# A change to a kernel

A Trainium2 kernel in Tile. Each change is traced through the code before it is run; then its result is given, and at the end why.

## The inputs

From the reference program:

~~~python
D_MODEL = 1024
BATCH = 1
SEQ = 512
DEPTH = 1
CHUNK = 64
N_MEM = 256
HEAD_DIM = 64
D_MIX = D_MODEL
FOX_HEADS = D_MIX // 2 // HEAD_DIM
CHK_HEADS = D_MIX // 2 // HEAD_DIM
D_FOX = FOX_HEADS * HEAD_DIM
D_CHK = CHK_HEADS * HEAD_DIM
LEFT_CHUNKS = 8
BAND = (LEFT_CHUNKS + 1) * CHUNK
MAX_REL = 128
N_REL = 2 * MAX_REL + 1
Q_BLOCK = 128
MEM_HEADS = 4
MEM_HEAD_DIM = D_MODEL // MEM_HEADS
D_FF = 4 * D_MODEL
EPS = 1e-6
D_IN = 3 * D_FOX + FOX_HEADS + 3 * D_CHK
D_MIX_2 = D_MODEL
ATT_HEADS = 8
ATT_KV_HEADS = 2
ATT_HEAD_DIM = 64
WINDOW = 128
ATT_BLOCK = 128
GLA_HEADS = 4
GLA_DK = 64
GLA_DV = 128
GLA_GATE_RANK = 16
GLA_TAU = 16.0
GLA_CHUNK = 64
PEER_HEADS = 8
PEER_QDIM = 256
N_KEYS = 128
N_EXPERTS = N_KEYS * N_KEYS
PEER_TOPK = 16
PEER_BLOCK = 128
NORM_EPS = 1e-6
ATT_Q_W = ATT_HEADS * ATT_HEAD_DIM
ATT_KV_W = ATT_KV_HEADS * ATT_HEAD_DIM
GLA_QK_W = GLA_HEADS * GLA_DK
GLA_V_W = GLA_HEADS * GLA_DV
IN_WIDTH = sum(IN_SIZES)
_drawn_inputs = setup_inputs
def setup_inputs(seed=0):
    out = dict(first_inputs(seed))
    for name, value in second_inputs(seed + 1).items():
        if name != "x":
            out[name + "_2"] = value
    return out
def setup_inputs(seed=0):
    import zlib
    import numpy as np
    out = dict(_drawn_inputs(seed))
    spreads = {}
    factors = {'b_ada_2': 6.126,
     'norm1_w_2': 8.0,
     'attn_sinks_2': 8.0,
     'gla_gate_bias_2': 8.0,
     'gla_norm_w_2': 8.0,
     'norm2_w_2': 8.0,
     'peer_wq_2': 7.655,
     'peer_subkeys_2': 7.643,
     'peer_u_2': 8.0,
     'peer_v_2': 7.606,
     'final_norm_w_2': 2.736}
    for name, (base, spread) in spreads.items():
        noise = np.random.default_rng([zlib.crc32(name.encode()), seed]).standard_normal(out[name].shape)
        drawn = base * np.exp(spread * noise) if base else spread * noise
        out[name] = __import__('jax').numpy.asarray(drawn.astype(out[name].dtype))
    for name, factor in factors.items():
        out[name] = (out[name] * factor).astype(out[name].dtype)
    return out
~~~

## The kernel

This version passes the check below. Parts that the changes do not touch are left out, as marked.

~~~python
from contextlib import ExitStack
import numpy as np
import concourse.bass as bass
import concourse.tile as tile
from concourse import mybir
from concourse.masks import make_identity
F32 = mybir.dt.float32
F32R = mybir.dt.float32r
BF = mybir.dt.bfloat16
I32 = mybir.dt.int32
U32 = mybir.dt.uint32
AF = mybir.ActivationFunctionType
OP = mybir.AluOpType
AX = mybir.AxisListType
PSUM = bass.MemoryType.PSUM
S = 512
D = 1024
NT = S // 128
BIG = 1e30
EPS = 1e-6
class Cols:
    def __init__(self, pool, nt, tag="hT"):
        self.hi = pool.tile([128, nt, 8, 128], F32R, name=tag + "hi")
        self.lo = pool.tile([128, nt, 8, 128], F32R, name=tag + "lo")
    def tile(self, t, k):
        return tuple(x[:, t, k, :] for x in (self.hi, self.lo))
    def span(self, t0, t1, k):
        return tuple(x[:, t0:t1, k, :] for x in (self.hi, self.lo))
class Net:
    def __init__(self, tc, a, out):
        self.tc, self.nc, self.a, self.out = tc, tc.nc, a, out
    BANKS = {"mm": 3, "lg": 2, "pt": 2, "pv": 1}
    def bank(self, tag="mm"):
        return self.psum.tile([128, 512], F32, name=tag, bufs=self.BANKS[tag])
    def pools(self, c, wide, raw, hl, side=None):
        P = lambda name, bufs: c.enter_context(self.tc.tile_pool(reuse_waits="tile", name=name, bufs=bufs, side=side))
        return wide, P("wraw", raw), P("whl", hl)
    def weights(self, src, sub=None):
# ... lines 39 to 41 left out
        raw = raw_p.tile([128, wide], F32, name="wraw")[:, :r * c]
        self.load = nc.sync.dma_start(raw, src.rearrange("p a b -> p (a b)"))
        hi = hl_p.tile([128, wide], F32R, name="whi")[:, :r * c]
        lo = hl_p.tile([128, wide], F32R, name="wlo")[:, :r * c]
# ... lines 46 to 50 left out
    def mm3(self, ps, w, x, start, stop):
        mm = self.nc.tensor.matmul
        mm(ps, w[0], x[0], start=start, stop=False)
        mm(ps, w[0], x[1], start=False, stop=False)
        mm(ps, w[1], x[0], start=False, stop=stop)
    def rsq(self, ms):
        nc = self.nc
        v = self.small.tile([128, 1], F32, name="rv")
        nc.gpsimd.tensor_scalar(v, ms[:, 0:1], EPS, ms[:, 1:2], op0=OP.add, op1=OP.add)
        y = self.small.tile([128, 1], F32, name="ry")
        nc.gpsimd.tensor_tensor(y, v, self.mhalf, op=OP.pow)
        return y
    def bcast_row(self, pool, src, n, name, eng=None, **kw):
        t = pool.tile([128, n], F32, name=name, **kw)
        (eng or self.nc.gpsimd).dma_start(t, bass.AP(tensor=src.tensor, offset=src.offset, ap=[[0, 128], [1, n]]))
        return t
    def square(self, x, ms):
        junk = self.small.tile([128, 512], BF, name="junk", bufs=2)
        self.nc.scalar.activation(junk, x, AF.Square, scale=D ** -0.5, accum_out=ms)
    def norm(self, xt, g, shift=None, out=None, then=None):
        nc = self.nc
        ms = self.small.tile([128, 2], F32, name="ms")
# ... lines 73 to 75 left out
        h = self.row.tile([128, D], F32, name="rowt") if out is None else out
# ... lines 77 to 84 left out
    def to_T(self, h, hT, t):
        nc = self.nc
        for half in range(2):
            pt = self.bank("pt").rearrange("p (a b) -> p a b", a=4)
            for i in range(4):
                d = half * 4 + i
                nc.tensor.transpose(pt[:, i, :], h[:, d * 128:(d + 1) * 128], self.ident)
            k = slice(half * 4, half * 4 + 4)
            nc.scalar.activation(hT.hi[:, t, k, :], pt, AF.Copy)
            nc.vector.tensor_sub(hT.lo[:, t, k, :], pt, hT.hi[:, t, k, :].bitcast(F32))
    def row_hl(self, hT, i, u):
        u = u.rearrange("p (t n) -> p t n", n=128)
        self.nc.scalar.activation(hT.hi[:, :, i, :], u, AF.Copy)
        self.nc.vector.tensor_sub(hT.lo[:, :, i, :], u, hT.hi[:, :, i, :].bitcast(F32))
    def proj_T(self, ws, x, nt, evacs, tags=("mm", "mm")):
        parts = len(ws)
        banks = [[self.bank(tags[n % len(tags)]) for _ in range(2)] for n in range(parts)]
# ... lines 102 to 112 left out
    def flush(self, keep=0):
        while len(self.put_off) > keep:
            self.put_off.pop(0)()
    def proj_rows(self, ws, x, nt, evac):
        for t in range(nt):
            ps = self.bank()
            for kc, w in enumerate(ws):
                n = w[0].shape[2]
                for kk in range(4):
                    k = kc * 4 + kk
                    self.mm3(ps[:, :n], x.tile(t, k), (w[0][:, kk, :], w[1][:, kk, :]), k == 0, k == 7)
            self.flush(1)
            evac(t, ps[:, :n])
    def post(self, ms, halves, xt):
        nc = self.nc
        r = self.rsq(ms)
        for i in range(2):
            sl = slice(i * 512, (i + 1) * 512)
            nc.vector.scalar_tensor_tensor(xt[:, sl], halves[i], r[:, 0:1], xt[:, sl], op0=OP.mult, op1=OP.add)
    def out_proj(self, src, hT, g, then):
        nc = self.nc
        w0 = [self.weights(src[0, 0]), self.weights(src[0, 1])]
        y0 = self.acc.tile([128, NT, 512], F32, name="y0")
        ms = self.small.tile([128, NT, 2], F32, name="msy", bufs=1)
        def first(t, ps):
            self.square(ps, ms[:, t, 0:1])
            nc.vector.tensor_mul(y0[:, t, :], ps, g[:, 0:512])
        self.proj_rows(w0, hT, NT, first)
        w1 = [self.weights(src[1, 0]), self.weights(src[1, 1])]
        def second(t, ps):
            self.square(ps, ms[:, t, 1:2])
            y = self.row.tile([128, D], F32, name="rowt")[:, 0:512]
            nc.vector.tensor_mul(y, ps, g[:, 512:])
            self.post(ms[:, t, :], (y0[:, t, :], y), self.x[:, t, :])
            then(t)
        self.proj_rows(w1, hT, NT, second)
    def softmax(self, p, w, negmax):
        nc = self.nc
        s = self.small.tile([128, 1], F32, name="sum")
        nc.scalar.activation(p, p, AF.Exp, bias=negmax, scale=-1.0, accum_out=s)
        r = self.small.tile([128, 1], F32, name="rsum")
        nc.vector.reciprocal(r, s)
        nc.vector.tensor_scalar(p, p, r[:, 0:1], None, op0=OP.mult)
    def p_T(self, ps, nb, pp):
        nc = self.nc
        pT = pp.tile([128, 8, 128], F32, name="pT", bufs=2)
        blocks = [p[:, n * 128:(n + 1) * 128] for p in ps for n in range(nb)]
        per = 4 if nb in (1, 2, 4) else 3
        for b0 in range(0, 2 * nb, per):
            group = blocks[b0:b0 + per]
            pt = self.bank("pt").rearrange("p (a b) -> p a b", a=4)
            for n, x in enumerate(group):
                nc.tensor.transpose(pt[:, n, :], x, self.ident)
            nc.scalar.activation(pT[:, b0:b0 + len(group), :], pt[:, 0:len(group), :], AF.Copy)
        return pT[:, 0:2 * nb, :].rearrange("p (j n) t -> p j n t", j=2)
    def attention_pair(self, q, k, v, i, addends, ps, pp):
        nc = self.nc
        rows = [slice(64 * j, 64 * j + 64) for j in range(2)]
        for t in range(NT):
# ... lines 172 to 176 left out
            for j in range(2):
                p = pp.tile([128, S], F32, name="p")
                nm = self.small.tile([128, 1], F32, name="nm")
# ... lines 180 to 188 left out
    def add_square(self, y, sqs, n, pool):
        sq = pool.tile([128, S], F32, name="ysq", bufs=3)
        self.nc.scalar.activation(sq, y, AF.Square)
        if n in (0, 3):
            sqs.append(sq)
        else:
            self.nc.gpsimd.tensor_add(sqs[0], sqs[0], sq)
    def norm_yT(self, ys, sqs, g):
        nc = self.nc
        ms = self.bank("lg")
        for n, sq in enumerate(sqs):
            nc.tensor.matmul(ms, self.ones, sq, start=n == 0, stop=n == 1)
        r = self.neg_rsq(ms, 1.0 / 512)
        for n, y in enumerate(ys):
            nc.vector.scalar_tensor_tensor(y, y, g[:, n:n + 1], r, op0=OP.mult, op1=OP.mult)
    def mixer(self, hT):
        nc, a = self.nc, self.a
        with ExitStack() as c:
            big = c.enter_context(self.tc.tile_pool(reuse_waits="tile", name="mixbig", bufs=1))
            qkp = c.enter_context(self.tc.tile_pool(reuse_waits="tile", name="mixqk", bufs=4))
            pp = c.enter_context(self.tc.tile_pool(reuse_waits="tile", name="mixp", bufs=6))
            qk = {}
            v = {}
            def evac(name, ch):
                def f(m, ps):
                    n = name if name[1] == "q" else "k"
                    t = qk[name, ch * 2 + m] = qkp.tile([128, S], F32, name=n, bufs=5 if n == "k" else 4)
                    nc.scalar.activation(t, ps, AF.Copy, scale=-0.125 if name[1] == "q" else 1.0)
                return f
            def q_k(name, ch):
                w = self.weights(a["w_in_qk"][["fq", "fk", "cq", "ck"].index(name) * 2 + ch])
                self.proj_T([w], hT, NT, [evac(name, ch)])
            def val(name, i):
                v[name] = big.tile([128, NT, 512], F32, name=name)
                ws = [self.weights(a["w_in_v"][i, 0]), self.weights(a["w_in_v"][i, 1])]
                self.proj_rows(ws, hT, NT, lambda t, ps: nc.scalar.activation(v[name][:, t, :], ps, AF.Copy))
# ... lines 225 to 228 left out
            ct = big.tile([128, NT, 8], F32, name="ct")
            cs = big.tile([8, S], F32, name="cs")
# ... lines 231 to 234 left out
            gy = big.tile([128, 32], F32, name="gy")[:, 0:8]
# ... lines 236 to 238 left out
            def fox(i):
                def addend(h):
                    cb = self.bcast_row(pp, cs_d[h:h + 1, :], S, "hb", bufs=4)
                    def f(t, w):
                        b = pp.tile([128, S], F32, name="cbias", bufs=4)
                        nc.vector.tensor_scalar(b[:, :w], cb[:, :w], ct[:, t, h:h + 1], None, op0=OP.add)
                        nc.gpsimd.affine_select(out=b[:, w - 128:w], in_=b[:, w - 128:w], pattern=[[-1, 128]],
                                                compare_op=OP.is_ge, fill=BIG, base=0, channel_multiplier=1)
                        return b[:, :w]
                    return f
# ... lines 249 to 253 left out
            def chk(i):
                def addend(h):
                    b = pp.tile([128, S], F32, name="hb", bufs=4)
                    nc.gpsimd.dma_start(b, a["rel"][h])
                    nc.vector.tensor_scalar(b, b, -1.0, None, op0=OP.mult)
                    nc.gpsimd.memset(b[0:64, 448:512], BIG)
                    return lambda t, w: b[:, S - w:]
                ps = self.bank("pv")
                self.attention_pair(qk["cq", i], qk["ck", i], v["cv"], i, [addend(2 * i + j) for j in range(2)],
                                    ps, pp)
                nc.vector.tensor_copy(qk["cq", i], ps)
                self.add_square(qk["cq", i], sqs, i, pp)
# ... lines 266 to 284 left out
    def forget(self, hT, cs, ct):
        nc, a = self.nc, self.a
        pool = self.row
        tile8 = lambda n, dt=F32: pool.tile([128, 8, 128], dt, name="rowt")
        wfr = self.small.tile([128, 8, 8], F32, name="wfr", bufs=1)
# ... lines 290 to 296 left out
        ps = self.bank()
        for k in range(8):
            self.mm3(ps.rearrange("p (t n) -> p t n", n=128), (wf[0][:, k, :], wf[1][:, k, :]), hT.span(0, NT, k), k == 0, k == 7)
        bf = self.small.tile([8, 1], F32, name="bf", bufs=1)
        nc.gpsimd.dma_start(bf, a["b_fgt"].rearrange("o h -> h o"))
        zz = pool.tile([8, 2, S], F32, name="rowt")
# ... lines 303 to 305 left out
        one = self.small.tile([8, 1], F32, name="one8", bufs=1)
        nc.vector.memset(one, 1.0)
        nc.vector.tensor_tensor_scan(cs, one.to_broadcast([8, S]), z, 0.0, op0=OP.mult, op1=OP.add)
# ... lines 309 to 312 left out
    def logsig(self, e, z):
        nc = self.nc
        nc.scalar.activation(e, z, AF.Abs)
        nc.scalar.activation(e, e, AF.Exp, scale=-1.0)
        nc.vector.tensor_scalar(e, e, 1.0, None, op0=OP.add)
        nc.scalar.activation(e, e, AF.Ln)
        nc.vector.scalar_tensor_tensor(z, z, 0.0, e, op0=OP.min, op1=OP.subtract)
    def mem_kv(self, mk_d, mv_d, between):
        nc, a = self.nc, self.a
        g = self.bcast_row(self.gain, a["g_mem_kv"], D, "gain", nc.sync)
        with ExitStack() as c:
            mp = c.enter_context(self.tc.tile_pool(reuse_waits="tile", name="memT", bufs=1))
            mT = Cols(mp, 2, tag="mT")
            for t in range(2):
                m = self.row.tile([128, D], F32, name="rowt")
                nc.sync.dma_start(m, a["mem"][0, t * 128:(t + 1) * 128, :])
                self.to_T(self.norm(m, g, None, m), mT, t)
            mk = mp.tile([128, 8, 256], F32, name="mk")
            mv = mp.tile([128, 2, D], F32, name="mv")
            def evac(ch):
                return lambda m, ps: nc.scalar.activation(mk[:, ch * 2 + m, :], ps, AF.Copy)
# ... lines 334 to 342 left out
    def mem_attention(self, hT, mk, mv):
        nc, a = self.nc, self.a
        with ExitStack() as c:
            big = c.enter_context(self.tc.tile_pool(reuse_waits="tile", name="memq", bufs=1))
            pp = c.enter_context(self.tc.tile_pool(reuse_waits="tile", name="memp", bufs=6))
            ptp = c.enter_context(self.tc.tile_pool(reuse_waits="tile", name="mempt", bufs=2))
            mq = big.tile([128, 8, S], F32, name="mq")
            def evac(ch):
                return lambda m, ps: nc.scalar.activation(mq[:, ch * 2 + m, :], ps, AF.Copy, scale=-1.0 / 16)
# ... lines 352 to 355 left out
            for h in range(4):
                pT = ptp.tile([128, 2, S], F32, name="mpT")
                for t in range(NT):
# ... lines 359 to 362 left out
                    nm = self.small.tile([128, 1], F32, name="nm")
                    nc.vector.tensor_reduce(nm, lg[:, 0:256], axis=AX.X, op=OP.min)
                    p = pp.tile([128, 256], F32, name="mp")
                    s = self.small.tile([128, 1], F32, name="sum")
                    nc.scalar.activation(p, lg[:, 0:256], AF.Exp, bias=nm[:, 0:1], scale=-1.0, accum_out=s)
                    r = self.small.tile([128, 1], F32, name="rsum")
# ... lines 369 to 381 left out
    def feed_forward(self, hT, g, side, then):
        nc, a = self.nc, self.a
        with ExitStack() as c:
            rp = c.enter_context(self.tc.tile_pool(reuse_waits="tile", name="ffr", bufs=2))
            tp = c.enter_context(self.tc.tile_pool(reuse_waits="tile", name="fft", bufs=3))
            ap = c.enter_context(self.tc.tile_pool(reuse_waits="tile", name="ffacc", bufs=1))
            y = ap.tile([128, NT, D], F32, name="ffy")
            ms = self.small.tile([128, NT, 2], F32, name="msy", bufs=1)
            for gr in range(8):
                r = (rp.tile([128, 4, S], F32R, name="rhi"), rp.tile([128, 4, S], F32R, name="rlo"))
                def evac(ch):
                    def f(m, ps):
                        u = tp.tile([128, S], F32, name="ffu")
                        nc.scalar.activation(u, ps, AF.Relu)
                        nc.scalar.activation(u, u, AF.Square)
                        nc.scalar.activation(r[0][:, ch * 2 + m, :], u, AF.Copy)
                        nc.vector.tensor_sub(r[1][:, ch * 2 + m, :], u, r[0][:, ch * 2 + m, :].bitcast(F32))
                    return f
# ... lines 400 to 432 left out
    def modulation(self, mod, pool):
        nc, a = self.nc, self.a
        cs = pool.tile([128, 16], F32, name="cs")[:, 0:8]
        nc.gpsimd.dma_start(cs, a["c_2"].rearrange("o (k p) -> p (o k)", p=128))
        e = pool.tile([128, 16], F32, name="silu")[:, 0:8]
        nc.scalar.activation(e, cs, AF.Exp, scale=-1.0)
        nc.vector.tensor_scalar(e, e, 1.0, None, op0=OP.add)
        nc.vector.reciprocal(e, e)
        nc.vector.tensor_mul(cs, cs, e)
        for n in range(6):
            acc = pool.tile([128, D], F32, name="macc")
            for q in range(4):
                w = pool.tile([128, 2048], F32, name="wada")
                nc.sync.dma_start(w, a["w_ada_2"][n, q])
                for kk in range(2):
                    k = 2 * q + kk
                    wk = w[:, kk * D:(kk + 1) * D]
                    if k == 0:
                        nc.vector.tensor_scalar(acc, wk, cs[:, 0:1], None, op0=OP.mult)
                    else:
                        nc.vector.scalar_tensor_tensor(acc, wk, cs[:, k:k + 1], acc, op0=OP.mult, op1=OP.add)
                if q < 3:
                    yield
            hi = self.row.tile([128, D], F32R, name="rowt")
            nc.scalar.activation(hi, acc, AF.Copy)
            lo = self.row.tile([128, D], F32R, name="rowt")
            nc.gpsimd.tensor_sub(lo, acc, hi.bitcast(F32))
            b = self.row.tile([1, D], F32, name="rowt")
            nc.gpsimd.dma_start(b, a["b_ada_2"][:, n * D:(n + 1) * D])
            for half in range(2):
                sl = slice(half * 512, (half + 1) * 512)
                ps = self.bank("pv")
                nc.tensor.matmul(ps, self.ones_r, hi[:, sl], start=True, stop=False)
                nc.tensor.matmul(ps, self.ones_r, lo[:, sl], start=False, stop=True)
                nc.vector.tensor_add(b[:, sl], ps[0:1, :], b[:, sl])
            nc.gpsimd.dma_start(mod[n:n + 1, :], b)
            yield
    def mod_row(self, mod, n, pool=None):
        return self.bcast_row(pool or self.gain, mod[n:n + 1, :], D, "gain")
    def gla(self, qT, kT, b, v, gnw, outs, big, pp):
        nc = self.nc
        for i in range(2):
            att = pp.tile([128, 2, NT, 128], F32, name="att", bufs=1)
            bi = b[:, i, :]
            for lev in range(-1, 7):
                if lev < 0:
                    ql, kl = qT[i], kT[i]
                else:
                    m = 1 << lev
                    e = pp.tile([128, S], F32, name="ge")
                    bv = bi.rearrange("p (n w) -> p n w", w=2 * m)
                    ev = e.rearrange("p (n w) -> p n w", w=2 * m)
                    nc.gpsimd.tensor_sub(ev, bv, bv[:, :, m - 1:m].to_broadcast([128, S // (2 * m), 2 * m]))
                    nc.scalar.activation(e, e, AF.Abs)
                    nc.scalar.activation(e, e, AF.Exp, scale=-1.0)
                    ql = pp.tile([128, S], F32, name="gql")
                    nc.vector.tensor_mul(ql, qT[i], e)
                    kl = pp.tile([128, S], F32, name="gkl")
                    nc.gpsimd.tensor_mul(kl, kT[i], e)
                pss = [self.bank("mm").rearrange("p (a b) -> p a b", a=NT) for _ in range(2)]
                for t in range(NT):
                    c = slice(t * 128, (t + 1) * 128)
                    for j in range(2):
                        r = slice(64 * j, 64 * j + 64)
                        nc.tensor.matmul(pss[j][:, t, :], kl[r, c], ql[r, c], start=True, stop=True)
                for j, ps in enumerate(pss):
                    if lev < 0:
                        nc.vector.tensor_mul(att[:, j], ps, self.ident[:, None, :].to_broadcast([128, NT, 128]))
                    else:
                        nc.vector.copy_predicated(
                            att[:, j], self.levmask[:, lev:lev + 1, :].to_broadcast([128, NT, 128]), ps)
                yield
            qb = pp.tile([128, S], F32, name="gql")
            nc.scalar.activation(qb, bi, AF.Exp)
            last = bi.rearrange("p (t w) -> p t w", w=128)[:, :, 127:128]
            dec = self.small.tile([128, NT], F32, name="dec", bufs=2)
            nc.scalar.activation(dec[:, :, None], last, AF.Exp)
            nc.vector.tensor_mul(qb, qb, qT[i])
            kd = pp.tile([128, S], F32, name="gkl")
            nc.vector.tensor_sub(kd.rearrange("p (t w) -> p t w", w=128), last.to_broadcast([128, NT, 128]),
                                 bi.rearrange("p (t w) -> p t w", w=128))
            nc.scalar.activation(kd, kd, AF.Exp)
            nc.gpsimd.tensor_mul(kd, kd, kT[i])
            states = pp.tile([128, NT, 128], F32, name="gst", bufs=1)
            kdT = pp.tile([128, NT - 1, 128], F32, name="ge")
            pt = self.bank("pt").rearrange("p (a b) -> p a b", a=4)
            for t in range(NT - 1):
                nc.tensor.transpose(pt[:, t, :], kd[:, t * 128:(t + 1) * 128], self.ident)
            nc.scalar.activation(kdT, pt[:, 0:NT - 1, :], AF.Copy)
            for t in range(NT - 1):
                ps = self.bank("pt")
                nc.tensor.matmul(ps[:, 0:256], kdT[:, t, :], v[:, t, 128 + i * 256:128 + (i + 1) * 256],
                                 start=True, stop=True)
                for j in range(2):
                    r = slice(64 * j, 64 * j + 64)
                    src = ps[r, j * 128:(j + 1) * 128]
                    if t == 0:
                        nc.vector.tensor_copy(states[r, 1, :], src)
                    else:
                        nc.vector.scalar_tensor_tensor(states[r, t + 1, :], states[r, t, :], dec[r, t:t + 1], src,
                                                       op0=OP.mult, op1=OP.add)
            for j in range(2):
                h = 2 * i + j
                r = slice(64 * j, 64 * j + 64)
                ps = self.bank("pv")
                for t in range(NT):
                    c = slice(t * 128, (t + 1) * 128)
                    if t:
                        nc.tensor.matmul(ps[:, c], states[r, t, :], qb[r, c], start=True, stop=False)
                    nc.tensor.matmul(ps[:, c], v[:, t, 128 + h * 128:128 + (h + 1) * 128], att[:, j, t, :],
                                     start=t == 0, stop=True)
                o = big.tile([128, S], F32, name=f"g{'qk'[j]}{i}")
                nc.scalar.activation(o, ps, AF.Copy)
                sq = pp.tile([128, S], F32, name="gkl")
                nc.scalar.activation(sq, o, AF.Square)
                ms = self.bank("lg")
                nc.tensor.matmul(ms, self.ones, sq, start=True, stop=True)
                nc.vector.scalar_tensor_tensor(o, o, gnw[:, 0:1], self.neg_rsq(ms, 1.0 / 128), op0=OP.mult, op1=OP.mult)
                outs.append(o)
                yield
    def silu_times(self, o, g, pp):
        nc = self.nc
        e = pp.tile([128, S], F32, name="ge")
        nc.scalar.activation(e, g, AF.Exp)
        nc.gpsimd.tensor_mul(o, o, g)
        nc.scalar.activation(e, e, AF.Ln, bias=self.one[:, 0:1])
        nc.scalar.activation(e, e, AF.Exp, scale=-1.0)
        nc.vector.tensor_mul(o, o, e)
    def neg_rsq(self, ms, scale):
        nc = self.nc
        vy = self.row.tile([128, 2, S], F32, name="rowt")
        v, y = vy[:, 0, :], vy[:, 1, :]
        nc.scalar.activation(y, ms, AF.Ln, bias=self.eps[:, 0:1], scale=scale)
        nc.scalar.activation(y, y, AF.Exp, scale=-0.5)
        nc.scalar.activation(v, y, AF.Square, scale=(0.5 * scale) ** 0.5)
        nc.vector.scalar_tensor_tensor(v, ms, EPS / scale, v, op0=OP.add, op1=OP.mult)
        nc.vector.scalar_tensor_tensor(y, v, -1.5, y, op0=OP.add, op1=OP.mult)
        return y
    def window(self, heads, qT, kT, v, sink, nsink, pp):
        nc = self.nc
        rows = [slice(64 * j, 64 * j + 64) for j in range(2)]
        for i in heads:
            ps = self.bank("pv")
            for t in range(NT):
                nb = min(t + 1, 2)
                w = nb * 128
                c = slice(t * 128, (t + 1) * 128)
                lgs = [self.bank("lg") for _ in range(2)]
                for j in range(2):
                    nc.tensor.matmul(lgs[j][:, :w], qT[i][rows[j], c], kT[rows[j], (t + 1) * 128 - w:(t + 1) * 128],
                                     start=True, stop=True)
                pt = self.bank("pt").rearrange("p (a b) -> p a b", a=4)
                for j in range(2):
                    h = i + 4 * j
                    p = pp.tile([128, 256], F32, name="wp", bufs=3)
                    mx = self.small.tile([128, 1], F32, name="mx")
                    nc.vector.tensor_tensor_reduce(p[:, :w], lgs[j][:, :w], self.wmask[:, 256 - w:], 1.0, 3e38,
                                                   OP.add, OP.min, mx)
                    nm = self.small.tile([128, 1], F32, name="nm")
                    nc.vector.tensor_scalar(nm, mx, nsink[:, h:h + 1], None, op0=OP.min)
                    s = self.small.tile([128, 1], F32, name="sum")
                    nc.scalar.activation(p[:, :w], p[:, :w], AF.Exp, bias=nm[:, 0:1], scale=-1.0, accum_out=s)
                    es = self.small.tile([128, 1], F32, name="es")
                    nc.scalar.activation(es, sink[:, h:h + 1], AF.Exp, bias=nm[:, 0:1])
                    nc.vector.tensor_add(s, s, es)
                    nc.vector.reciprocal(s, s)
                    nc.vector.tensor_scalar(p[:, :w], p[:, :w], s[:, 0:1], None, op0=OP.mult)
                    for n in range(nb):
                        nc.tensor.transpose(pt[:, j * nb + n, :], p[:, n * 128:(n + 1) * 128], self.ident)
                pT = pp.tile([128, 4, 128], F32, name="wpT")
                nc.scalar.activation(pT[:, 0:2 * nb, :], pt[:, 0:2 * nb, :], AF.Copy)
                for n in range(nb):
                    for j in range(2):
                        nc.tensor.matmul(ps[rows[j], c], v[:, t + 1 - nb + n, j * 64:j * 64 + 64], pT[:, j * nb + n, :],
                                         start=n == 0, stop=n == nb - 1)
                if t == NT - 1:
                    nc.scalar.activation(qT[i], ps, AF.Copy)
                yield
    def mixer2(self, hT):
        nc, a = self.nc, self.a
        with ExitStack() as c:
            big = c.enter_context(self.tc.tile_pool(reuse_waits="tile", name="m2big", bufs=1))
            pp = c.enter_context(self.tc.tile_pool(reuse_waits="tile", name="m2p", bufs=2))
            self.levmask = big.tile([128, 7, 128], U32, name="levmask")
            nc.gpsimd.dma_start(self.levmask, self.levmask_d)
            self.window_mask(big)
            kT = big.tile([128, S], F32, name="akT")
            lru = self.row.tile([16, S + 256], F32, name="rowt")
            lr, up = lru[:, 0:S], lru[:, S:]
            nc.gpsimd.dma_start(up, a["gla_gate_up_2"][0])
            gb = big.tile([128, 2], F32, name="gb")
            nc.gpsimd.dma_start(gb, a["gla_gate_bias_2"].rearrange("o (i p) -> p (o i)", p=128))
            sink = big.tile([128, 24], F32, name="sink")[:, 0:8]
# ... lines 626 to 628 left out
            def keep(names, scale=1.0):
                def evac(m, ps):
                    t = tiles[names[m]] = big.tile([128, S], F32, name=names[m])
                    nc.scalar.activation(t, ps, AF.Copy, scale=scale)
                return evac
            def proj(ch, *args):
                self.proj_T([self.weights(a["w_in_qk_2"][ch])], hT, NT, [keep(*args)])
            def k_lr(m, ps):
                if m == 0:
                    nc.scalar.activation(kT, ps, AF.Copy)
                else:
                    nc.scalar.activation(lr, ps[0:16, :], AF.Copy)
# ... lines 641 to 643 left out
            z = big.tile([128, 2, S], F32, name="b")
            scr = self.row.tile([128, 2, S], F32, name="rowt")
# ... lines 646 to 651 left out
            reset = self.row.tile([128, NT, 128], F32, name="rowt")
# ... lines 653 to 657 left out
            v = big.tile([128, NT, 640], F32, name="v2")
# ... lines 659 to 662 left out
            T = lambda p, n: [tiles[f"{p}{i}"] for i in range(n)]
            nsink = big.tile([128, 24], F32, name="nsink")[:, 0:8]
            nc.vector.tensor_scalar(nsink, sink, -1.0, None, op0=OP.mult)
            gnw = big.tile([128, 1], F32, name="gnw")
# ... lines 667 to 688 left out
    def level_masks(self, out):
        nc = self.nc
        it = self.row.tile([128, 8, 128], I32, name="rowt")
# ... lines 692 to 695 left out
        ft = self.row.tile([128, 8, 128], F32, name="rowt")
# ... lines 697 to 700 left out
        ge = self.row.tile([128, 8, 128], F32, name="rowt")
        for lev in range(8):
            nc.vector.tensor_scalar(ge[:, lev, :], x, float(1 << lev), None, op0=OP.is_ge)
        mask = self.row.tile([128, 8, 128], U32, name="rowt")
        nc.vector.tensor_sub(mask[:, 0:7, :], ge[:, 0:7, :], ge[:, 1:8, :])
        nc.gpsimd.dma_start(out, mask[:, 0:7, :])
    def window_mask(self, pool):
        nc = self.nc
        self.wmask = pool.tile([128, 256], F32, name="wmask")
        nc.gpsimd.memset(self.wmask, 0.0)
        nc.gpsimd.affine_select(out=self.wmask[:, 0:128], in_=self.wmask[:, 0:128], pattern=[[1, 128]],
                                compare_op=OP.is_gt, fill=BIG, base=0, channel_multiplier=-1)
        nc.gpsimd.affine_select(out=self.wmask[:, 128:256], in_=self.wmask[:, 128:256], pattern=[[-1, 128]],
                                compare_op=OP.is_ge, fill=BIG, base=0, channel_multiplier=1)
    def top16(self, x, v, ix, pp, n):
        nc = self.nc
        nc.vector.max(v[:, 0:8], x)
        nc.vector.max_index(ix[:, 0:8], v[:, 0:8], x)
        y = pp.tile([128, n], F32, name=f"rest{n}")
        nc.vector.match_replace(y, v[:, 0:8], x, -3e38)
        nc.vector.max(v[:, 8:16], y)
        nc.vector.max_index(ix[:, 8:16], v[:, 8:16], y)
    def route(self, hT, psum, pk, sel, gates, fill):
        nc, a = self.nc, self.a
        sc0 = pk.tile([128, 16, 128], F32, name="sc0")
        with ExitStack() as c:
            big = c.enter_context(self.tc.tile_pool(reuse_waits="tile", name="rbig", bufs=1))
            pp = c.enter_context(self.tc.tile_pool(reuse_waits="tile", name="rp", bufs=2))
            n = NT - 1
            best = big.tile([128, n, 8, 16], F32, name="best")
            for h in range(8):
                v = pp.tile([128, n, 2, 16], F32, name="tv")
                ix = pp.tile([128, n, 2, 16], U32, name="ix")
                ws = [self.weights(a["peer_wq_2"][2 * h + two], nc.gpsimd) for two in range(2)]
                qs = [psum.tile([128, NT, 128], F32, name="q") for _ in range(2)]
# ... lines 736 to 740 left out
                for two in range(2):
                    m = 2 * h + two
                    skT = pp.tile([128, 128], F32, name="skT", bufs=4)
                    nc.gpsimd.dma_start(skT, a["peer_skT"][m])
                    qT = pp.tile([128, NT, 128], F32, name="qT")
                    nc.scalar.activation(qT, qs[two], AF.Copy)
                    ps = psum.tile([128, NT, 128], F32, name="sc")
                    for t in range(NT):
                        nc.tensor.matmul(ps[:, t, :], qT[:, t, :], skT, start=True, stop=True)
                    sc = pp.tile([128, n, 128], F32, name="sc")
# ... lines 751 to 758 left out
    def top_pairs(self, v, ix, n, best, sel, pp):
        nc = self.nc
        cand = pp.tile([128, n, 112], F32, name="cand")
# ... lines 762 to 765 left out
        pos = pp.tile([128, n, 16], U32, name="pos")
        for t in range(n):
            self.top16(cand[:, t, :], best[:, t, :], pos[:, t, :], pp, 112)
        u = pp.tile([128, 4, n, 16], U32, name="posu")
# ... lines 770 to 773 left out
        f = pp.tile([128, 5, n, 16], F32, name="posf")
        nc.vector.tensor_copy(f[:, 0:4], u)
        nc.vector.tensor_copy(f[:, 4], pos)
        ab = pp.tile([128, 2, n, 16], F32, name="posab")
# ... lines 778 to 780 left out
        ixf = pp.tile([128, n, 2, 16], BF, name="ixf")
        nc.vector.tensor_copy(ixf, ix)
        oh = pp.tile([128, 2, n * 16, 16], BF, name="oh")
# ... lines 784 to 790 left out
    def soften(self, best, gates, n):
        nc = self.nc
        g4 = gates.rearrange("p t (h k) -> p (t h) k", k=16)
        b4 = best.rearrange("p t h k -> p (t h) k")
        nc.vector.tensor_sub(g4, b4, b4[:, :, 0:1].to_broadcast([128, n * 8, 16]))
        nc.scalar.activation(g4, g4, AF.Exp)
        s = self.small.tile([128, n * 8], F32, name=f"gsum{n}", bufs=1)
        nc.vector.reduce_sum(s, g4, axis=AX.X)
        nc.vector.reciprocal(s, s)
        nc.vector.tensor_mul(g4, g4, s[:, :, None].to_broadcast([128, n * 8, 16]))
    def spread(self, sel, gates, psum, g, fill):
        nc = self.nc
        with ExitStack() as c:
            pp = c.enter_context(self.tc.tile_pool(reuse_waits="tile", name="sp", bufs=2))
            for t in range(1, NT):
                pt = psum.tile([128, 4, 128], F32, name="q")
# ... lines 807 to 809 left out
                st = pp.tile([128, 3, 128], F32, name="selT")
                nc.vector.tensor_copy(st, pt[:, 0:3, :])
                for b in range(8):
                    out = pp.tile([128, 128, 16], F32, name="gst")
                    for q in range(4):
                        c0 = b * 16 + q * 4
                        io = self.iotaf[:, None, :].to_broadcast([128, 4, 128])
                        oi = pp.tile([128, 4, 128], F32, name="oi", bufs=4)
# ... lines 818 to 820 left out
                        oj = pp.tile([128, 4, 128], F32, name="oj", bufs=4)
                        nc.vector.tensor_tensor(oj, st[:, 1, c0:c0 + 4, None].to_broadcast([128, 4, 128]), io,
                                                op=OP.is_equal)
                        ps = psum.tile([128, 4, 128], F32, name="g")
# ... lines 825 to 829 left out
    def sparse(self, h2, sc0, sel, gates, pp, rp, y):
        nc, a = self.nc, self.a
        best = rp.tile([128, 1, 8, 16], F32, name="best0", bufs=1)
        ei = []
        def tops():
            for h in range(8):
                v = rp.tile([128, 1, 2, 16], F32, name="tv")
                ix = rp.tile([128, 1, 2, 16], U32, name="ix")
# ... lines 838 to 842 left out
                e = rp.tile([128, 2, 16], F32, name="ef")
# ... lines 844 to 846 left out
                ei.append(rp.tile([128, 2, 16], I32, name="ei", bufs=8))
# ... lines 848 to 850 left out
        hid = rp.tile([128, 128], F32, name="hid", bufs=1)
        def rows_of(n, k):
            r = pp.tile([128, D], F32, name="rows")
            nc.gpsimd.indirect_dma_start(out=r, out_offset=None, in_=a["peer_v_2" if n else "peer_u_2"],
                                         in_offset=bass.IndirectOffsetOnAxis(ap=ei[k // 16][:, n, k % 16:k % 16 + 1],
                                                                             axis=0))
            return r
        for _ in range(6):
# ... lines 859 to 876 left out
    def peer(self, hT, h2d, x4d, mod):
        nc, a, tc = self.nc, self.a, self.tc
        DT = S - 128
        KEPT, EARLY = 8, 40
# ... lines 881 to 883 left out
        with ExitStack() as c:
            P = lambda name, bufs, **kw: c.enter_context(tc.tile_pool(reuse_waits="tile", name=name, bufs=bufs, **kw))
# ... lines 886 to 890 left out
            sel = keep.tile([128, NT, 2, 128], F32, name="sel")
            gates = keep.tile([128, NT, 128], F32, name="gates")
            y = keep.tile([128, D], F32, name="ysparse")
            h2t = keep.tile([128, D], F32, name="h2t")
# ... lines 895 to 899 left out
            def hid(limit=128):
# ... lines 901 to 906 left out
                ps = hid_ps.tile([128, DT], F32, name="hidT")
# ... lines 908 to 911 left out
                t = (kept_p if j < KEPT else away_p if aside else hs_p).tile([128, DT], F32, name="aside" if aside else "hs")
# ... lines 913 to 917 left out
            def early(n):
                for _ in range(n):
                    hid(EARLY)
            with ExitStack() as c2:
                psum = c2.enter_context(tc.tile_pool(reuse_waits="tile", name="rpsum", bufs=2, space=PSUM))
# ... lines 923 to 928 left out
            outs = [[outs_p.tile([128, 512], F32, name=f"o{t}{half}") for half in range(2)] for t in range(NT - 1)]
            c3 = c.enter_context(ExitStack())
            rows_p = c3.enter_context(tc.tile_pool(reuse_waits="tile", name="prows", bufs=5))
            r0 = c3.enter_context(tc.tile_pool(reuse_waits="tile", name="r0", bufs=2))
# ... lines 933 to 935 left out
            def load_g(n, parts):
                if n not in gjs:
                    gjs[n] = ga_p.tile([128, DT // 16, 8, 16], F32, name="gj", bufs=2)
                for q in parts:
                    b = slice(q * part, (q + 1) * part)
                    nc.sync.dma_start(gjs[n][:, b], g[b, :, n * 8:n * 8 + 8, :].rearrange("b i j t -> i b j t"))
            def back(p):
                if p < 128 and KEPT <= order[p] < EARLY:
                    i = order[p]
                    hs[i] = back_p.tile([128, DT], F32, name="back")
                    nc.sync.dma_start(hs[i], away[i - KEPT])
            def out(p):
# ... lines 948 to 957 left out
                ah = ga_p.tile([128, DT], F32R, name="ah")
                nc.scalar.activation(ah, x, AF.Copy)
                al = ga_p.tile([128, DT], F32R, name="al")
# ... lines 961 to 973 left out
            def step():
                nonlocal n_u, done
                n_u += 1
                with tc.issue_after(self.lo.ins):
                    while done < n_u * 7 // 5:
                        next(work, None)
                        done += 1
# ... lines 981 to 995 left out
            for t in range(NT):
                xt = fin.tile([128, D], F32, name="fx")
                nc.gpsimd.dma_start(xt, x4d[t])
                o = fin.tile([128, D], F32, name="fo", bufs=2)
# ... lines 1000 to 1004 left out
    def block2(self, mod, hT):
        nc, a, tc = self.nc, self.a, self.tc
        with ExitStack() as c:
            oT = self.mixer2(hT)
            accp = c.enter_context(tc.tile_pool(reuse_waits="tile", name="acc2", bufs=1))
            g1 = self.mod_row(mod, 2, accp)
            s2 = accp.tile([128, D], F32, name="scale2")
# ... lines 1012 to 1017 left out
            pad = self.ctx.enter_context(tc.tile_pool(reuse_waits="tile", name="pad", bufs=1, side="right"))
            pad.tile([128, 24], F32, name="pad")
# ... lines 1020 to 1023 left out
            def half(n):
                sl = slice(n * 512, (n + 1) * 512)
                def f(t, ps):
                    y = self.row.tile([128, D], F32, name="rowt")[:, 0:512]
                    nc.vector.tensor_mul(y, ps, g1[:, sl])
                    (nc.vector if n else nc.gpsimd).tensor_add(self.x[:, t, sl], self.x[:, t, sl], y)
                    if n:
                        fin(t)
                return f
            def fin(t):
                h = self.norm(self.x[:, t, :], s2, sh)
                self.put_off.append(lambda: self.to_T(h, hT, t))
                if t == 0:
                    nc.gpsimd.dma_start(h2d, h)
                nc.gpsimd.dma_start(x4d[t], self.x[:, t, :])
# ... lines 1039 to 1043 left out
    def build(self, ctx):
        tc, nc, a = self.tc, self.nc, self.a
        self.ctx, self.put_off = ctx, []
        P = lambda name, bufs, **kw: ctx.enter_context(tc.tile_pool(reuse_waits="tile", name=name, bufs=bufs, **kw))
        self.const = P("const", 1)
        self.small = P("small", 4)
        self.hT = Cols(P("hT", 1), NT)
        with ExitStack() as c:
            args = self.before_peer(c)
        self.peer(*args)
    def before_peer(self, ctx):
        tc, nc, a = self.tc, self.nc, self.a
        P = lambda name, bufs, **kw: ctx.enter_context(tc.tile_pool(reuse_waits="tile", name=name, bufs=bufs, **kw))
        self.psum = P("psum", 8, space=PSUM)
        self.row = P("row", 3)
# ... lines 1059 to 1061 left out
        self.ident = const.tile([128, 128], F32, name="ident")
        make_identity(nc, self.ident)
        ones = self.row.tile([128, 128], F32, name="rowt")
        nc.gpsimd.memset(ones, 1.0)
        self.ones_r = const.tile([128, 128], F32R, name="ones")
# ... lines 1067 to 1069 left out
        self.one = const.tile([128, 1], F32, name="one")
        nc.vector.memset(self.one, 1.0)
        self.eps = const.tile([128, 1], F32, name="eps")
        nc.vector.memset(self.eps, EPS)
        self.mhalf = const.tile([128, 1], F32, name="mhalf")
        nc.vector.memset(self.mhalf, -0.5)
        const.tile([128, 8], F32, name="pad")
        ii = self.row.tile([128, 128], I32, name="rowt")
        nc.gpsimd.iota(ii, pattern=[[1, 128]], base=0, channel_multiplier=0)
        self.iotaf = const.tile([128, 128], F32, name="iotaf")
        const.tile([128, 24], F32, name="pad2")
        nc.vector.tensor_copy(self.iotaf, ii)
        def gain(name):
            return self.bcast_row(self.gain, a[name], D, "gain")
        def normed(gname, hT):
            g = gain(gname)
            def then(t):
                h = self.norm(self.x[:, t, :], g)
                self.put_off.append(lambda: self.to_T(h, hT, t))
            return then
# ... lines 1090 to 1092 left out
        with tc.tile_pool(reuse_waits="tile", name="xin", bufs=4) as xin:
            def first():
                g = gain("g_mix_pre")
                for t in range(NT):
                    xt = xin.tile([128, D], F32, name="xin")
                    nc.sync.dma_start(xt, a["x"][0, t * 128:(t + 1) * 128, :])
                    self.to_T(self.norm(xt, g, None, xt), hT, t)
            self.mem_kv(mk_d, mv_d, first)
        yT = self.mixer(hT)
        self.x = P("x", 1).tile([128, NT, D], F32, name="x")
        nc.gpsimd.dma_start(self.x, a["x"][0].rearrange("(t p) d -> p t d", p=128))
        with ExitStack() as c1:
            keep = c1.enter_context(tc.tile_pool(reuse_waits="tile", name="b1keep", bufs=1))
            self.acc = c1.enter_context(tc.tile_pool(reuse_waits="tile", name="acc", bufs=1))
            mk = keep.tile([128, 8, 256], F32, name="mk")
            nc.gpsimd.dma_start(mk, mk_d)
            mv = keep.tile([128, 2, D], F32, name="mv")
# ... lines 1110 to 1116 left out
        with ExitStack() as c1:
            mp = c1.enter_context(tc.tile_pool(reuse_waits="tile", name="mod1", bufs=1))
            mod = tc.dram_tile([6, D], F32, name="mod")
            self.levmask_d = tc.dram_tile([128, 7, 128], U32, name="levmask_d")
            s1 = mp.tile([128, D], F32, name="scale1")
            sh = []
            def then(t):
                if t == 0:
                    n1 = self.row.tile([128, D], F32, name="rowt")
                    w = a["norm1_w_2"]
                    nc.gpsimd.dma_start(n1, bass.AP(tensor=w.tensor, offset=w.offset, ap=[[0, 128], [1, D]]))
                    nc.vector.scalar_tensor_tensor(s1, self.mod_row(mod, 1), 1.0, n1, op0=OP.add, op1=OP.mult)
                    sh.append(self.mod_row(mod, 0))
                h = self.norm(self.x[:, t, :], s1, sh[0])
                self.put_off.append(lambda: self.to_T(h, hT2, t))
            self.feed_forward(hT, gain("g_ff_post"), self.modulation(mod, mp), then)
        return (*self.block2(mod, hT2), mod)
def stat(w):
    n = w.shape[1]
    return np.ascontiguousarray(w.reshape(8, 128, n // 256, 256).transpose(2, 1, 0, 3))
def rows(w):
    n = w.shape[1]
    return np.ascontiguousarray(w.reshape(2, 4, 128, n // 512, 512).transpose(3, 0, 2, 1, 4))
# ... lines 1140 to 1183 left out
def kernel(**inputs):
# ... lines 1185 to 1188 left out
    a = {n: nc.dram_tensor(n, v.shape, mybir.dt.from_np(v.dtype), kind="ExternalInput").ap()
         for n, v in arrays.items()}
    out = nc.dram_tensor("out", (1, S, D), F32, kind="ExternalOutput").ap()
# ... lines 1192 to 1197 left out
~~~

## The check

Each version is built for the chip and then run in the instruction-level simulator with its race detector on. The run must end, and the outputs must be finite and agree with the reference within bounds. A version can fail by a data race, a semaphore race, a deadlock, NaN or inf, wrong values, a read of memory that it has not written, or a refusal by the build. The simulator fills memory that was never written with NaN and refuses most reads of bytes that still belong to an earlier tile. Tile gives a tile its slot at its first write; tiles of one tag take their slots in the order in which the code first writes them, while other ready work may be reordered; a deadlock over slots is found when the kernel is built.

## Change 1, to the kernel above

~~~diff
--- before.py
+++ after.py
@@ -474,47 +474,54 @@
         for i in range(2):
             att = pp.tile([128, 2, NT, 128], F32, name="att", bufs=1)
             bi = b[:, i, :]
-            for lev in range(-1, 7):
-                if lev < 0:
-                    ql, kl = qT[i], kT[i]
-                else:
-                    m = 1 << lev
-                    e = pp.tile([128, S], F32, name="ge")
-                    bv = bi.rearrange("p (n w) -> p n w", w=2 * m)
-                    ev = e.rearrange("p (n w) -> p n w", w=2 * m)
-                    nc.gpsimd.tensor_sub(ev, bv, bv[:, :, m - 1:m].to_broadcast([128, S // (2 * m), 2 * m]))
-                    nc.scalar.activation(e, e, AF.Abs)
-                    nc.scalar.activation(e, e, AF.Exp, scale=-1.0)
-                    ql = pp.tile([128, S], F32, name="gql")
-                    nc.vector.tensor_mul(ql, qT[i], e)
-                    kl = pp.tile([128, S], F32, name="gkl")
-                    nc.gpsimd.tensor_mul(kl, kT[i], e)
-                pss = [self.bank("mm").rearrange("p (a b) -> p a b", a=NT) for _ in range(2)]
+            ps = [self.bank("mm").rearrange("p (a b) -> p a b", a=NT) for _ in range(2)]
+            for t in range(NT):
+                c = slice(t * 128, (t + 1) * 128)
+                for j in range(2):
+                    r = slice(64 * j, 64 * j + 64)
+                    nc.tensor.matmul(ps[j][:, t, :], kT[i][r, c], qT[i][r, c], start=True, stop=True)
+            for j in range(2):
+                nc.vector.tensor_mul(att[:, j], ps[j], self.ident[:, None, :].to_broadcast([128, NT, 128]))
+            yield
+            for lev in range(7):
+                m = 1 << lev
+                n = S // (2 * m)
+                halves = lambda x: [x.rearrange("p (n h w) -> p n h w", h=2, w=m)[:, :, h, :] for h in range(2)]
+                e = pp.tile([128, S], F32, name="ge", bufs=3)
+                w = pp.tile([128, S], F32, name="gw", bufs=3)
+                (b0, b1), (e0, e1), (w0, w1) = halves(bi), halves(e), halves(w)
+                mid = b0[:, :, m - 1:m].to_broadcast([128, n, m])
+                nc.gpsimd.tensor_sub(e0, mid, b0)
+                nc.vector.tensor_sub(e1, b1, mid)
+                nc.scalar.activation(e, e, AF.Exp)
+                nc.vector.tensor_mul(w0, halves(kT[i])[0], e0)
+                nc.vector.tensor_mul(w1, halves(qT[i])[1], e1)
+                ps = self.bank("mm").rearrange("p (j a b) -> p j a b", j=2, a=NT)
                 for t in range(NT):
                     c = slice(t * 128, (t + 1) * 128)
                     for j in range(2):
                         r = slice(64 * j, 64 * j + 64)
-                        nc.tensor.matmul(pss[j][:, t, :], kl[r, c], ql[r, c], start=True, stop=True)
-                for j, ps in enumerate(pss):
-                    if lev < 0:
-                        nc.vector.tensor_mul(att[:, j], ps, self.ident[:, None, :].to_broadcast([128, NT, 128]))
-                    else:
-                        nc.vector.copy_predicated(
-                            att[:, j], self.levmask[:, lev:lev + 1, :].to_broadcast([128, NT, 128]), ps)
+                        nc.tensor.matmul(ps[:, j, t, :].rearrange("p (n w) -> p n w", w=m), w[r, c],
+                                         halves(w[r, c])[1], start=True, stop=True)
+                mask = halves(self.levmask[:, lev, :])[1][:, None]
+                nc.vector.copy_predicated(
+                    att.rearrange("p j t (n h w) -> p (j t) n h w", h=2, w=m)[:, :, :, 1, :],
+                    mask.to_broadcast([128, 2 * NT, 64 // m, m]),
+                    ps.rearrange("p j t (n w) -> p (j t) n w", w=m))
                 yield
-            qb = pp.tile([128, S], F32, name="gql")
+            qb = pp.tile([128, S], F32, name="gw", bufs=3)
             nc.scalar.activation(qb, bi, AF.Exp)
             last = bi.rearrange("p (t w) -> p t w", w=128)[:, :, 127:128]
             dec = self.small.tile([128, NT], F32, name="dec", bufs=2)
             nc.scalar.activation(dec[:, :, None], last, AF.Exp)
             nc.vector.tensor_mul(qb, qb, qT[i])
-            kd = pp.tile([128, S], F32, name="gkl")
+            kd = pp.tile([128, S], F32, name="gw", bufs=3)
             nc.vector.tensor_sub(kd.rearrange("p (t w) -> p t w", w=128), last.to_broadcast([128, NT, 128]),
                                  bi.rearrange("p (t w) -> p t w", w=128))
             nc.scalar.activation(kd, kd, AF.Exp)
             nc.gpsimd.tensor_mul(kd, kd, kT[i])
             states = pp.tile([128, NT, 128], F32, name="gst", bufs=1)
-            kdT = pp.tile([128, NT - 1, 128], F32, name="ge")
+            kdT = pp.tile([128, NT - 1, 128], F32, name="ge", bufs=3)
             pt = self.bank("pt").rearrange("p (a b) -> p a b", a=4)
             for t in range(NT - 1):
                 nc.tensor.transpose(pt[:, t, :], kd[:, t * 128:(t + 1) * 128], self.ident)
@@ -543,7 +550,7 @@
                                      start=t == 0, stop=True)
                 o = big.tile([128, S], F32, name=f"g{'qk'[j]}{i}")
                 nc.scalar.activation(o, ps, AF.Copy)
-                sq = pp.tile([128, S], F32, name="gkl")
+                sq = pp.tile([128, S], F32, name="gw", bufs=3)
                 nc.scalar.activation(sq, o, AF.Square)
                 ms = self.bank("lg")
                 nc.tensor.matmul(ms, self.ones, sq, start=True, stop=True)
@@ -552,7 +559,7 @@
                 yield
     def silu_times(self, o, g, pp):
         nc = self.nc
-        e = pp.tile([128, S], F32, name="ge")
+        e = pp.tile([128, S], F32, name="ge", bufs=3)
         nc.scalar.activation(e, g, AF.Exp)
         nc.gpsimd.tensor_mul(o, o, g)
         nc.scalar.activation(e, e, AF.Ln, bias=self.one[:, 0:1])
~~~

### Trace

1. The diff, hunk by hunk.
- Hunk 1a: level -1 is pulled out of the loop: two "mm" banks `ps[0]`, `ps[1]`, matmuls of `kT[i][r, c]` by `qT[i][r, c]`, `tensor_mul` with `ident` into `att[:, j]`.
- Hunk 1b: levels 0..6: tag "ge" gets bufs=3; new tag "gw" (bufs=3) replaces "gql" and "gkl". `e0`, `e1`, `w0`, `w1` are half views; `Abs` is removed, `Exp` has scale 1.
- Hunk 1c: one "mm" bank per level, viewed [128, j=2, a=4, b=64]; matmul of `w[r, c]` by `halves(w[r, c])[1]`; one `copy_predicated` over both heads.
- Hunk 1d: `qb`, `kd` move to "gw"; `kdT` to "ge" with bufs=3.
- Hunk 2: `sq` moves to "gw".
- Hunk 3: `e` in `silu_times` gets bufs=3.

2. Level -1. `rows` 0..63 go to `ps[0]` and 64..127 to `ps[1]`, two live tiles and so two banks. Each matmul is start=True, stop=True into 128 columns, four per bank, 512 fp32 in all. `att[:, j]` is written whole by the two `tensor_mul` lines before any `copy_predicated`. Two of three "mm" slots are held and are freed after the multiplies.

3. Is `e` or `w` read before it is written? With lev=0: m=1, n=256, views [128, 256, 1]; lev=3: m=8, n=32; lev=6: m=64, n=4. `e0` (h=0) is written by `nc.gpsimd.tensor_sub`, `e1` (h=1) by `nc.vector.tensor_sub`; 2·n·m = 512 columns, so `activation(e, e, AF.Exp)` reads only written bytes. `w0` and `w1` likewise cover all 512 columns before the matmuls read `w[r, c]`. All GpSimd operands are SBUF.

4. Can the Exp overflow without `Abs`? The old factor was exp(-|b - mid|), with mid at index m-1 of each 2m group. New: `e0` = mid - b0 for positions at or before mid, `e1` = b1 - mid for positions after. `qb = exp(bi)` and `kd = exp(last - bi)` show `b` as a running sum of non-positive log gates, reset per 128 tile. Groups of 2m ≤ 128 stay inside a tile, so both differences are ≤ 0 and equal -|b - mid|. The lines that form `b` are left out of `mixer2`. On the printed uses every exponent lies in (0, 1].

5. Values. Output partition is the column of `w[r, c]` (128 positions); output column is the second-half position (64 of them). For a partition in a first half, the entry is k·e0 times q·e1, the wanted decay. For a partition in a second half it is q·q, finite garbage. Does the mask exclude it? `mask` = `ge[lev] - ge[lev+1]`, 1 where 2^lev ≤ x < 2^(lev+1). The lines forming `x` are left out of `level_masks`. If the mask picks pairs split at this level with key before query, the key lies in the first half and the query in the second. The second-half slice of the mask then holds all its ones. No fault follows from the printed lines.

6. Shapes of `copy_predicated`. lev=0: out [128, 8, 64, 1]; mask [128, 64, 1] → [128, 1, 64, 1] → [128, 8, 64, 1]; source [128, 8, 64, 1]. lev=6: all [128, 8, 1, 64]. The merge (j t) holds: `att` strides 512 and 128, `ps` strides 256 and 64. One PSUM input, all starting at partition 0. The four-dimensional patterns fit.

7. The matmul operands. Stationary `w[r, c]` is [64, 128]; moving is [64, 64/m, m] with step 2m, the same start partition as the stationary. The output is [128, 64/m, m], contiguous 64 columns. Flags are start=True, stop=True with nothing accumulating, so clearing the written-bits of the bank harms no earlier column. The Trainium skill does not say that a moving operand with a step of 2 is refused.

8. The shared bank. Before, `pss = [self.bank("mm") ... for _ in range(2)]` gave each head a bank. Now `ps = self.bank("mm").rearrange("p (j a b) -> p j a b", j=2, a=NT)` is one tile of 2 KiB per partition. Run for lev=0:
- t=0, j=0: operands on partitions 0..63 (row tile 0), output partitions 0..127, columns 0..63, bytes 0..255.
- t=0, j=1: operands on partitions 64..127 (row tile 64), output partitions 0..127, columns 256..319, bytes 1024..1279.
- t=2: columns 128..191 and 384..447. t=3: columns 192..255 and 448..511.
Neighbours on TensorE alternate row tile 0 and row tile 64, and both write all four quadrants of one bank.

9. Does anything keep the two apart? The Trainium skill, "TensorE: Matmul & The Clock Gate", states that the row tile comes from the operands' start partition, and that matmuls on distinct row groups run concurrently, starting about 4 ns apart, though they start and end in program order. Program order therefore does not remove the overlap. The Trainium skill, "PSUM — Partial Sum Buffer", states that different row tiles may not access one bank at the same time, that software must synchronise them, and that two such writes into one bank and quadrant raise the collision error at four or more fp32 columns; here each has 64. Disjoint columns do not help, since the guard is by bank and quadrant. Tile gives two TensorE instructions on one tile queue order only. Both matmuls read the finished `w`, and no dependency puts a semaphore between them. This is a bank conflict, at the first pair of lev=0, i=0, on every schedule.

10. Slots of "gw", three. In the level loop each `w` is freed after its eight matmuls. In the tail: `qb` lives until the j=1 output matmuls, `kd` until the three transposes, `sq` until its `ones` matmul. First writes run `qb`, `kd`, `sq`(j=0), `sq`(j=1); at most three are live, and the fourth takes the slot of `kd`, whose readers do not depend on it. No cycle.

11. Slots of "ge", three: `e` is freed after the two multiplies, `kdT` after three matmuls, `silu_times` uses one per call. All printed uses agree on bufs=3. The interleaving with `window` is left out of `mixer2`; "mm" demand per level falls from two to one.

12. Space. Before: ge, gql, gkl at 2 slots × 2 KiB = 12 KiB per partition. After: ge and gw at 3 × 2 KiB = 12 KiB. Unchanged.

13. Weighing. Steps 3 to 7 and 10 to 12 give no fault. Step 9 gives a certain one: unsynchronised TensorE writes from row tiles 0 and 64 into one "mm" bank. The open point is whether the builder refuses this before the run; the printed lines do not show that. The forecast is a PSUM bank conflict, reported as a data race at the first level's matmuls.

Verdict before the run: it fails with a data race (chance of passing: 10 in 100).

### Result

The version failed with a data race.

~~~text
PsumBankConflict: PSUM bank conflict (core 0): PE WRITE(mm_7725) and the earlier PE WRITE(mm_7725) both use PSUM bank 4, partitions 0-31, and nothing orders them: the earlier instruction is PE instruction #4423 and engine PE is only synchronized with PE instructions through #4412. PSUM collision: two Tensor Engine matmuls from different row tiles (stationary operands at SBUF partitions 0 and 64, tiling mode 64x128) write the same PSUM bank quadrant (partitions 0-127 and 0-127) without ordering. The PE array runs different row tiles of one tiling mode concurrently; on trn2 this is NRT error 1004 (PSUM_COLLISION) at 4 or more fp32 columns per matmul and silently wrong sums at 1-2 columns.
Prior Instruction I-7726 :  PE Matmult wait:S[Activation_49]>=596 out=[dt.float32@mm_7725_set:[[512, 128], [1, 64]]] in=[dt.float32@gw_7719_set+1:[[512, 64], [2, 64]], dt.float32@gw_7719_set:[[512, 64], [1, 128]]] start_tensor_calc=True stop_tensor_calc=True tile_size=(64, 128) tile_position=(0, 0) 
Current Instruction I-7727 :  PE Matmult out=[dt.float32@mm_7725_set+256:[[512, 128], [1, 64]]] in=[dt.float32@gw_7719_set+32769:[[512, 64], [2, 64]], dt.float32@gw_7719_set+32768:[[512, 64], [1, 128]]] start_tensor_calc=True stop_tensor_calc=True tile_size=(64, 128) tile_position=(64, 0) 
~~~

## Trying a fix

Step 9 found this. I-7726 and I-7727 are its first pair: stationary `gw_7719` at partitions 0 and 64, outputs at columns 0 and 256 of `mm_7725`, bank 4, with PE synchronized only through #4412. A repair needs one bank per row tile.

~~~diff
--- before.py
+++ after.py
@@ -497,16 +497,17 @@
                 nc.vector.tensor_mul(w0, halves(kT[i])[0], e0)
                 nc.vector.tensor_mul(w1, halves(qT[i])[1], e1)
-                ps = self.bank("mm").rearrange("p (j a b) -> p j a b", j=2, a=NT)
+                pss = [self.bank("mm")[:, 0:256].rearrange("p (a b) -> p a b", a=NT) for _ in range(2)]
                 for t in range(NT):
                     c = slice(t * 128, (t + 1) * 128)
                     for j in range(2):
                         r = slice(64 * j, 64 * j + 64)
-                        nc.tensor.matmul(ps[:, j, t, :].rearrange("p (n w) -> p n w", w=m), w[r, c],
+                        nc.tensor.matmul(pss[j][:, t, :].rearrange("p (n w) -> p n w", w=m), w[r, c],
                                          halves(w[r, c])[1], start=True, stop=True)
                 mask = halves(self.levmask[:, lev, :])[1][:, None]
-                nc.vector.copy_predicated(
-                    att.rearrange("p j t (n h w) -> p (j t) n h w", h=2, w=m)[:, :, :, 1, :],
-                    mask.to_broadcast([128, 2 * NT, 64 // m, m]),
-                    ps.rearrange("p j t (n w) -> p (j t) n w", w=m))
+                for j in range(2):
+                    nc.vector.copy_predicated(
+                        att[:, j].rearrange("p t (n h w) -> p t n h w", h=2, w=m)[:, :, :, 1, :],
+                        mask.to_broadcast([128, NT, 64 // m, m]),
+                        pss[j].rearrange("p t (n w) -> p t n w", w=m))
                 yield
             qb = pp.tile([128, S], F32, name="gw", bufs=3)
~~~

Each head now writes its own live "mm" tile, so row tiles 0 and 64 never share a bank while both tiles are live. A bank that changes head is first read by `copy_predicated`, and the next writer waits for that read. Two of three "mm" slots are held, as before the change, and SBUF use is unchanged. The half-width views and mask rest partly on left-out lines of `level_masks`, so wrong values remain a small risk that the first fault may have hidden. Chance of passing: 88 in 100.

The patched version passed the check.

The run confirms that the two-bank form passes; it was not run on a chip. The patch cures the fault by separating the row tiles. It gives up the shared bank and the single predicated copy over both heads, and keeps the half-width work. "A repair needs one bank per row tile" is too strict: a wait between the matmuls of the two row tiles would also order them. "first read by `copy_predicated`" is false for the banks of level -1: `tensor_mul` reads those. The mask's meaning stays inferred from left-out lines.

## Why change 1 failed

The deciding rule is in the Trainium skill, "PSUM — Partial Sum Buffer": TensorE writes from different row tiles of one tiling mode may not meet unsynchronised in one bank and quadrant, whatever their columns. Before the change `pss` protected these lines with one bank per head. A chip would be harmed (not run): the same page reports error 1004 at four or more fp32 columns per matmul, and these have 64.

The trace in hindsight. The forecast was right. Steps 8 and 9 decided it, and their numbers hold: row tiles 0 and 64, at the first pair of lev=0.

Step 4 is false in "every exponent lies in (0, 1]": the exponents are ≤ 0, and it is the factors after `Exp` that lie in that range.

Steps 4 and 5 rested on left-out lines (`b`, `x`), and step 11 on the unseen interleaving. The patched version keeps the halves, the mask slice, the step-2 moving operand and the "ge" and "gw" tags, and it passed, so those doubts close for this check in the simulator. The doubt of step 13 is settled: the build accepted the failing version, and the fault showed in the run.

To carry over. When a change packs several matmul outputs into one PSUM tile, check the start partition of each matmul's operands. Matmuls from different row tiles of one tiling mode that write the same quadrants need separate banks, or a wait or an explicit drain, even at disjoint columns.
